# A change to a kernel

A Trainium2 kernel in Tile. Each change is traced through the code before it is run; then its result is given, and at the end why.

## The inputs

From the reference program:

~~~python
D_MODEL = 2048
BATCH = 1
SEQ = 256
DEPTH = 2
N_HEADS = 16
HEAD_DIM = 128
N_KV_HEADS = 4
Q_GROUP = N_HEADS // N_KV_HEADS
ATT_WIDTH = N_HEADS * HEAD_DIM
KV_WIDTH = N_KV_HEADS * HEAD_DIM
MOBA_BLOCK = 256
MOBA_TOPK = 3
Q_CHUNK = 128
SWA_WINDOW = 128
SWA_BLOCK = 128
NUM_BUCKETS = 32
MAX_DISTANCE = 128
D_FF = 5504
CONV_WIDTH = 3
N_A_LAYERS = DEPTH // 2
N_B_LAYERS = DEPTH - N_A_LAYERS
ALPHA = (2.0 * DEPTH) ** 0.25
BETA = (8.0 * DEPTH) ** -0.25
LN_EPS = 1e-5
NEG = -1e30
kernel_name = "yoco_moba_swa_convffn_deepnorm"
_drawn_inputs = setup_inputs
def setup_inputs(seed: int = 0) -> dict:
    key = jax.random.key(seed)
    ks = jax.random.split(key, 16)
    f32 = jnp.float32
    nrm = lambda k, shape, s: jax.random.normal(k, shape, f32) * s
    x = nrm(ks[0], (BATCH, SEQ, D_MODEL), 1.0)
    rel_bias = nrm(ks[1], (NUM_BUCKETS, N_HEADS), 0.5)
    qkv_scale = jnp.concatenate([jnp.ones((2 * ATT_WIDTH,), f32), jnp.full((ATT_WIDTH,), BETA, f32)])
    moba_w_qkv = nrm(ks[2], (N_A_LAYERS, D_MODEL, 3 * ATT_WIDTH), D_MODEL ** -0.5) * qkv_scale
    moba_w_o = nrm(ks[3], (N_A_LAYERS, ATT_WIDTH, D_MODEL), BETA * ATT_WIDTH ** -0.5)
    kv_scale = jnp.concatenate([jnp.ones((KV_WIDTH,), f32), jnp.full((KV_WIDTH,), BETA, f32)])
    swa_w_kv = nrm(ks[4], (D_MODEL, 2 * KV_WIDTH), D_MODEL ** -0.5) * kv_scale
    swa_w_q = nrm(ks[5], (N_B_LAYERS, D_MODEL, ATT_WIDTH), D_MODEL ** -0.5)
    swa_sinks = nrm(ks[6], (N_B_LAYERS, N_HEADS), 1.0)
    swa_w_o = nrm(ks[7], (N_B_LAYERS, ATT_WIDTH, D_MODEL), BETA * ATT_WIDTH ** -0.5)
    ffn_w_up = nrm(ks[8], (DEPTH, D_MODEL, 2 * D_FF), D_MODEL ** -0.5)
    ffn_conv_w = nrm(ks[9], (DEPTH, CONV_WIDTH, 2 * D_FF), CONV_WIDTH ** -0.5)
    ffn_conv_b = nrm(ks[10], (DEPTH, 2 * D_FF), 0.01)
    ffn_w_down = nrm(ks[11], (DEPTH, D_FF, D_MODEL), BETA * D_FF ** -0.5)
    ln_g = 1.0 + nrm(ks[12], (DEPTH, 2, D_MODEL), 0.02)
    ln_b = nrm(ks[13], (DEPTH, 2, D_MODEL), 0.02)
    return {"x": x, "rel_bias": rel_bias, "moba_w_qkv": moba_w_qkv, "moba_w_o": moba_w_o,
            "swa_w_kv": swa_w_kv, "swa_w_q": swa_w_q, "swa_sinks": swa_sinks, "swa_w_o": swa_w_o,
            "ffn_w_up": ffn_w_up, "ffn_conv_w": ffn_conv_w, "ffn_conv_b": ffn_conv_b,
            "ffn_w_down": ffn_w_down, "ln_g": ln_g, "ln_b": ln_b}
def setup_inputs(seed=0):
    import zlib
    import numpy as np
    out = dict(_drawn_inputs(seed))
    spreads = {}
    factors = {'swa_sinks': 25.728, 'ffn_conv_b': 8.0, 'rel_bias': 2.822, 'swa_w_q': 2.747}
    for name, (base, spread) in spreads.items():
        noise = np.random.default_rng([zlib.crc32(name.encode()), seed]).standard_normal(out[name].shape)
        drawn = base * np.exp(spread * noise) if base else spread * noise
        out[name] = __import__('jax').numpy.asarray(drawn.astype(out[name].dtype))
    for name, factor in factors.items():
        out[name] = (out[name] * factor).astype(out[name].dtype)
    return out
~~~

## The kernel

This version passes the check below. Parts that the changes do not touch are left out, as marked.

~~~python
import math
from contextlib import ExitStack
from itertools import cycle
import numpy as np
import concourse.bass as bass
import concourse.tile as tile
from concourse import mybir
from concourse.masks import make_identity
from concourse._compat import with_exitstack
F32 = mybir.dt.float32
F32R = mybir.dt.float32r
AF = mybir.ActivationFunctionType
ALU = mybir.AluOpType
AX = mybir.AxisListType
P = 128
T = 256
D = 2048
KB = D // P
NH = 16
KVH = 4
GRP = NH // KVH
DFF = 5504
FT = DFF // P
NCH = D // 512
NBUCKET = 32
MAXD = 128
SWA = 128
ALPHA = math.sqrt(2.0)
EPS = 1e-5
NEG = -1e30
SCALE = P ** -0.5
UL = 384
RAW_FIRST = 5
RAW_BUFS = 7
DMA_SCRATCH = 4096
HALF_BUFS = 4
AHEAD = HALF_BUFS - 1
HW = 1024
SHIFT = 8
PAD = 64
LINE = 8
SPARE = 4
WARM = 18
MEASURE = ((36, 38), (4, 3))
ENDING = 4
COLS = 2 * (((0, 4), (4, 8), (8, 12), (12, 16)),)
WINDOW_BLOCKS = 2 * (HALF_BUFS + SPARE)
WINDOW = WINDOW_BLOCKS // 2
OPENING = 4
TURNS = 12
TWO_ORDER = [(k, c) for k in range(12) for c in range(2)] + [(k, c) for c in range(2) for k in range(12, KB)]
QUADS = ((16, 12, 6, 6), (16, 12, 6, 0))
LEAD = ((7, 1), (7, 1))
TRAIL = (11, 4)
WO_LEAD = [(k, c) for c in range(2) for k in range(8, 12)] + [(k, 0) for k in range(12, 14)]
WO_MID = [(14, 0), (15, 0)]
WO_LAST = [(k, 1) for k in range(12, 16)]
S_EARLY = 8
S_DIRECT = 3
S_HELD = 4
SUM_AT = {3: 0, 1: 1, 2: 2, 4: 3}
TWO_QUADS = ((0, 1, 6, 2, 4, 5, 7, 3), (5, 4, 0, 1, 2, 3))
SUMS_AHEAD = (0, 1)
SUMS_AT = {8: 0, 9: 1, 10: 2, 11: 3, 12: 4, 13: 5}
QUAD_LIST = [(l, n, j) for l in range(2) for n in range(4) for j in range(QUADS[l][n] // 2)]
DOWN_QUADS = [[q for q in QUAD_LIST if q[0] == l and q[1] < 2] for l in range(2)]
WO_QUADS = [[(l, 2, j) for j in range(QUADS[l][2] // 2)] for l in range(2)]
def quad_halves(l, n):
    if n >= 2:
        return wo_halves(QUADS[l][n])
    q = QUADS[l][n]
    plain = [(k, c) for c in range(2) for k in range(2 * q, FT)]
    two = lambda *b: ("w", *b, *(plain.pop(0) for _ in range(2 - len(b))))
    order = [two() for _ in range(LEAD[l][n])]
    tight = max(q - (len(plain) - (n * (WINDOW_BLOCKS + 2 * TRAIL[l]) or 6)) // 2, 0)
    for i, j in enumerate(j for j in TWO_QUADS[n] if 2 * j < q):
        for x in range(2):
            a, b = (4 * j + 2 * x, 0), (4 * j + 2 * x + 1, 0)
            sums = [("t", j, 2 * x), ("t", j, 2 * x + 1)]
            if i < tight - (0 if x else q // 2):
                order += [sums[0], two(a, b), sums[1]]
            else:
                order += [sums[0], two(a), sums[1], two(b)]
        order.append(two((4 * j + 1, 1), (4 * j + 3, 1)))
    return order + [two() for _ in range(len(plain) // 2)]
def wo_halves(q):
    halves = lambda bs: [("w", *bs[i:i + 2]) for i in range(0, len(bs), 2)]
    if q == 6:
        order = halves([(2 * p + 1, c) for c in range(2) for p in range(q)] + [(12, 0), (13, 0)])
        for i, j in enumerate((2, 0, 1)):
            t = [("t", j, x) for x in range(4)]
            order += t[:2] + halves([(4 * j, 0), (4 * j + 2, 0)]) + t[2:] + (halves(WO_MID) if i == 0 else [])
# ... lines 93 to 97 left out
    order = halves(WO_LEAD)
    sums, others = [("t", j, i) for j in range(len(q) // 2) for i in range(4)], halves(mid)
    while sums:
        order += [sums.pop(0)] + others[:1]
        others = others[1:]
    return order + others + halves(WO_LAST)
def raw_halves(l, n):
    return [h[1:] for h in quad_halves(l, n) if h[0] == "w"]
@with_exitstack
def trunk(ctx: ExitStack, tc: tile.TileContext, wst, wq, xT_in, x_in, relb, umask, sinks, conv_in, ln_g, ln_b, out):
    nc = tc.nc
    ctx.enter_context(tc.manual_schedule())
    const = ctx.enter_context(tc.tile_pool(name="const", bufs=1))
    stat = ctx.enter_context(tc.tile_pool(name="stat", bufs=4))
    big = ctx.enter_context(tc.tile_pool(name="big", bufs=1))
    wpool = ctx.enter_context(tc.tile_pool(name="wpool", bufs=RAW_BUFS))
    spool = ctx.enter_context(tc.tile_pool(name="spool", bufs=HALF_BUFS))
    psum = ctx.enter_context(tc.tile_pool(name="psum", bufs=4, space=bass.MemoryType.PSUM))
    dram = ctx.enter_context(tc.tile_pool(name="dram", bufs=1, space=bass.MemoryType.DRAM))
    gbp = ctx.enter_context(tc.tile_pool(name="gbp", bufs=1))
    tsum = {q: dram.tile([4, P, HW], F32, name=f"t{i}") for i, q in enumerate(QUAD_LIST)}
    source, used = [], iter(range(wst.shape[0]))
    def next_halves(width, shift=0):
        return [(wst[next(used)], shift) for _ in range(width * D // (P * HW))]
    def next_quads(l, n):
        return [(tsum[l, n, h[1]][h[2]] if h[0] == "t" else wst[next(used)], 0) for h in quad_halves(l, n)]
    for l, width in enumerate((D, KVH * P)):
        if QUADS[l][3]:
            source += next_halves(D // 2) + next_halves(D, SHIFT) + next_quads(l, 3) + next_halves(D, SHIFT)
        else:
            source += next_halves(width) + next_halves((2 * D, KVH * P + D)[l], SHIFT)
        source += next_quads(l, 2) + next_halves(D // 2) if QUADS[l][2] else next_halves(D)
        source += next_halves(2 * DFF, SHIFT) + next_quads(l, 0) + next_quads(l, 1)
    source, shifts = zip(*source)
    n_halves = len(source)
    raws, halves, aside = {}, {}, {}
    todo = {"load": 0, "high": 0, "low": 0}
    reach, placed = {}, {}
    def pieces(u):
        return (slice(0, HW // 2), slice(HW // 2, HW)) if u < RAW_FIRST else (slice(0, HW),)
    def load_weights(behind=None):
        u = todo["load"]
        if u < n_halves:
            raws[u] = wpool.tile([P, HW], F32, name="raw")
            for j, c in enumerate(pieces(u)):
                nc.sync.dma_start(raws[u][:, c], source[u][:, c])
                if behind:
                    behind(j)
            todo["load"] += 1
    def home(tile, j):
        return [tile[:, k:k + 2, :].rearrange("p a b -> p (a b)") for k in (4 * j, 4 * j + 2)]
    def high_upto(i, behind=None):
        while todo["high"] <= min(i, n_halves - 1):
# ... lines 151 to 153 left out
            else:
                wh = spool.tile([P, HW], F32R, name="wh")
                wl = spool.tile([P, HW + PAD], F32R, name="wl")[:, shifts[s]:shifts[s] + HW]
            halves[s] = placed[s] = (wh, wl)
            for j, c in enumerate(pieces(s)):
                nc.scalar.activation(wh[:, c], raws[s][:, c], AF.Copy)
                if len(pieces(s)) > 1:
                    low_piece(s, c)
                if behind:
                    behind(j)
            todo["high"] += 1
    def low_piece(s, c):
        wh, wl = placed[s]
        nc.vector.tensor_tensor(out=wl[:, c], in0=raws[s][:, c], in1=wh[:, c].bitcast(F32), op=ALU.subtract)
    def split_upto(i, behind=None):
        while todo["low"] <= min(i, n_halves - 1):
            s = todo["low"]
            high_upto(s, behind)
            if len(pieces(s)) == 1:
                low_piece(s, slice(0, HW))
            placed.pop(s)
            raws.pop(s)
            load_weights()
            todo["low"] += 1
    slot = {"now": 0}
    before, behind, between_splits, ahead_of_splits = {}, {}, [], {}
    def at(n, f, *a, first=False):
        fs = before.setdefault(slot["now"] + n, [])
        fs.insert(0 if first else len(fs), (f, a))
    def soon(n, f, *a):
        ahead_of_splits.setdefault(slot["now"] + n, []).append((f, a))
    def pe_at(n, f, *a):
        behind.setdefault(slot["now"] + n, []).append((f, a))
    def run(agenda):
        for n in sorted(n for n in agenda if n <= slot["now"]):
            for f, a in agenda.pop(n):
                f(*a)
    def step():
        run(behind)
        slot["now"] += 1
    nexth = {"i": 0}
    def take(ahead=AHEAD):
# ... lines 196 to 198 left out
        if i in reach:
            run(before)
        upto = max(i + ahead, reach.get(i, 0))
        if between_splits:
            high_upto(upto)
# ... lines 204 to 207 left out
    big.tile([P, LINE], F32, name="gap")
    xT = big.tile([P, KB, 2 * T], F32R, name="xT")
    res = big.tile([P, 2, D], F32, name="res")
    st = big.tile([P, NH, 2 * T], F32R, name="st")
    def load_input():
        xc = res.rearrange("p t (a c) -> p (t a) c", c=T)
        def load_x(k, n=2, queue=nc.sync):
            queue.dma_start(xc[:, k:k + n], xT_in[:, k:k + n, :])
        def split_x(k, n=2):
            ks = slice(k, k + n)
            nc.scalar.activation(xT[:, ks, 0:T], xc[:, ks], AF.Copy)
            nc.vector.tensor_tensor(out=xT[:, ks, T:2 * T], in0=xc[:, ks], in1=xT[:, ks, 0:T].bitcast(F32),
                                    op=ALU.subtract)
        load_weights(lambda j: load_x(j, 1, nc.scalar))
        for u in range(1, RAW_FIRST):
            load_weights()
# ... lines 224 to 237 left out
    def load_residual(t):
        nc.sync.dma_start(res[:, t, :], x_in[t * P:(t + 1) * P, :])
    for t in range(2):
        at(84 + 6 * t, load_residual, t)
    ident = const.tile([P, P], F32, name="ident")
    make_identity(nc, ident)
    warm = psum.tile([P, 512], F32, name="at")
    for _ in range(WARM):
        nc.tensor.transpose(warm[:, 0:P], ident, ident)
    few = const.tile([P, 56], F32, name="few")
# ... lines 248 to 253 left out
    sk = const.tile([P, NH], F32, name="sk")
    nsk = const.tile([P, NH], F32, name="nsk")
    def load_sinks():
        nc.sync.dma_start(sk, bass.AP(tensor=sinks.tensor, offset=sinks.offset, ap=[[0, P], [1, NH]]))
    at(98, load_sinks)
    def sum_weights(q, i):
        w, t = wq[QUAD_LIST.index(q)], tsum[q]
        def add(o, a):
            nc.gpsimd.dma_start(o, a, accum_op=ALU.add, max_dma_last_dim=8 * HW)
        if i < 4:
            nc.sync.dma_start(t[i], w[(0, 1, 1, 2)[i]])
        elif i < 6:
            add(t[i - 4], w[3])
        else:
            add(t[i - 4], t[(0, 2)[i - 6]])
    def plan_sums(quads, n0, period):
        for j, q in enumerate(quads):
            for i, m in ((0, 0), (1, 2), (4, 4), (2, 5), (5, 6), (3, 8), (6, 9), (7, 13)):
                at(n0 + int(j * period + m), sum_weights, q, i)
    def sums_at_end(q):
        for n, i in enumerate((0, 1, 4, 2, 5, 3, 6, 7)):
            at(1 + n, sum_weights, q, i)
    def load_bias(bias, l, h0, h1):
        (nc.gpsimd if l else nc.sync).dma_start(bias[:, h0:h1, :], relb[:, h0:h1, :])
    def mask_bias(bias, mask, h0, h1):
        b = bias[:, h0:h1, :]
        nc.vector.scalar_tensor_tensor(b, b, 1 / SCALE, mask.to_broadcast([P, h1 - h0, 2 * P]), op0=ALU.mult, op1=ALU.add)
    def cols(w, j):
        return w[:, j * P:(j + 1) * P]
    def ws_unit(acc):
        o = acc[:, 0:T]
        def high(wh, k, j, stop=False):
            nc.tensor.matmul(acc, cols(wh, j), xT[:, k, :], start=(k == 0), stop=stop)
        def low(wl, k, j):
            nc.tensor.matmul(o, cols(wl, j), xT[:, k, 0:T], start=False, stop=False)
# ... lines 289 to 303 left out
        def row(n, first):
            o, moving = (acc[:, 0:T], slice(0, T)) if n else (acc, slice(0, 2 * T))
            for k in range(KB):
                nc.tensor.matmul(o, cols(pair[k // 8][n], k % 8), xT[:, k, moving], start=(first and k == 0),
                                 stop=(not first and k == KB - 1), skip_group_check=True)
# ... lines 309 to 319 left out
        def high(u, t, ks):
            part = lambda a: a.rearrange("p (s t c) -> p s t c", s=2, t=2)[:, :, t, :]
            for k in ks:
                nc.tensor.matmul(part(accs[u]), cols(pair[u][k // 8][0], k % 8), part(xT[:, k, :]),
                                 start=(t == 0 and k == 0), stop=False)
# ... lines 325 to 340 left out
        def __init__(self, src, nk):
            self.src, self.nk, self.half, self.pos = src, nk, None, 0
        def block(self, ahead=AHEAD):
            if self.pos % 2 == 0:
                self.half = take(ahead)
            j = self.pos % 2
            self.pos += 1
            return [w[:, j * 512:(j + 1) * 512] for w in self.half]
        def mm(self, acc, k, t, wh, wl, first=0):
            sh = self.src(k)[:, t * P:(t + 1) * P]
            sl = self.src(k)[:, T + t * P:T + (t + 1) * P]
            nc.tensor.matmul(acc, sh, wh, start=(k == first), stop=False)
            nc.tensor.matmul(acc, sh, wl, start=False, stop=False)
            nc.tensor.matmul(acc, sl, wh, start=False, stop=(k == self.nk - 1))
# ... lines 355 to 390 left out
    def acc_tile():
        return psum.tile([P, 512], F32, name="acc")
    def minus(out, a, b):
        nc.vector.tensor_tensor(out=out, in0=a, in1=b, op=ALU.subtract)
    def by_block(a):
        return a.rearrange("p (a b) -> p a b", b=P)
    def four_sums(f, out):
        nc.vector.tensor_tensor(out=by_block(out[:, 0:T]), in0=by_block(f[:, 0, :]), in1=f[:, :, P:T], op=ALU.subtract)
        s = lambda i: out[:, i * P:(i + 1) * P]
        minus(s(2), s(1), f[:, 0, 0:P])
        nc.vector.tensor_tensor(out=s(3), in0=f[:, 1, 0:P], in1=s(2), op=ALU.add)
    def pair_sums(y, f, sm, a, b):
        def whole():
            z = y.bitcast(F32)
            nc.vector.tensor_tensor(out=f, in0=z[:, :, 0:T], in1=z[:, :, T:2 * T], op=ALU.add)
        def combine():
            four_sums(f, sm)
        return whole, combine, lambda: split_four(sm, a, b)
    def split_four(sm, a, b):
        nc.scalar.activation(a, by_block(sm), AF.Copy)
        minus(b, by_block(sm), a.bitcast(F32))
    def scale_shift():
        return [gbp.tile([P, D], F32, name=f"gb{i}") for i in range(2)]
    def two_chunks(l, which, n, src, quad_sums, fold, measure, at_end, scratch, at_half={}):
        order = quad_halves(l, which)
        if which == 1:
            order = order[:-WINDOW]
        place = lambda k, t: (src(k)[:, t * P:(t + 1) * P], src(k)[:, T + t * P:T + (t + 1) * P])
        total = lambda p, i: tuple(a[:, SUM_AT[i], :] for a in quad_sums(p))
        def products(h):
            if h[0] == "t":
                two = tuple(enumerate((2 * h[1], 2 * h[1] + 1)))
                name, i = (("s1", 1), ("s3", 3), ("s2", 2), ((0, 1), 0))[h[2]]
                return [(name, total(p, i) if i else place(2 * p + 1, 1), x) for x, p in two]
            out = []
            for j, (k, c) in enumerate(h[1:]):
                if k >= 2 * QUADS[l][which]:
                    out += [((c, t), place(k, t), j) for t in range(2)]
                elif k % 2 == 0:
# ... lines 430 to 435 left out
        steps = [products(h) for h in order]
        last = {key: hx for hx, ps in enumerate(steps) for key, _, _ in ps}
        if which == 1:
            last[1, 0] = last[1, 1] = None
        left = {key: sum(key == k for ps in steps for k, _, _ in ps) for key in last}
        banks, begun = {}, set()
        def bank(key):
            if key not in banks:
                banks[key] = acc_tile() if isinstance(key, tuple) else psum.tile([P, 512], F32, name="at")
            return banks[key]
        def chain(at_once):
            w = [scratch()[:, i * 512:(i + 1) * 512] for i in range(3)]
            at(0, nc.scalar.activation, w[0], banks["a"], AF.Copy)
            for m, (name, op, i, j, c, t) in enumerate((("s2", ALU.add, 1, 0, 0, 0), ("s3", ALU.add, 2, 1, 0, 1),
                                                        ("s1", ALU.subtract, 1, 1, 1, 0),
                                                        ("s1", ALU.subtract, 2, 2, 1, 1))):
                m, later = (m, 0) if at_once else (2 * m, 1)
                at(m, combine_banks, w[i], banks[name], w[j], op)
                at(m + later, fold, n + c, t, w[0 if name == "s2" else i])
        def evac(n, t, acc):
            fold(n, t, acc)
            if measure:
                measure(n, t)
        def combine_banks(o, a, b, op):
            nc.vector.tensor_tensor(out=o, in0=a, in1=b, op=op)
        quads_end = max(last[k] for k in ("a", "s1", "s2", "s3"))
        first_end = max(last[0, t] for t in range(2))
        ready = first_end <= quads_end + 3
        close = which == 1 and len(steps) <= quads_end + 8
        for hx, ps in enumerate(steps):
            for f in at_half.get(hx, ()):
                f()
            wh, wl = take()
            for key, a, j in ps:
                left[key] -= 1
                c = slice(j * 512, (j + 1) * 512)
                stop = left[key] == 0 and last[key] is not None
                nc.tensor.matmul(bank(key), a[0], wh[:, c], start=key not in begun, stop=False)
                nc.tensor.matmul(bank(key), a[0], wl[:, c], start=False, stop=False)
                nc.tensor.matmul(bank(key), a[1], wh[:, c], start=False, stop=stop)
                begun.add(key)
            step()
            if ready and hx == max(first_end, quads_end):
                for t in range(2):
                    at(0, fold, n, t, banks[0, t])
                chain(True)
                for t in range(2):
                    if measure and at_end:
                        at(MEASURE[l][0] + t if which == 0 else 4, measure, n, t)
            if not ready and hx == quads_end:
                chain(close)
            if not ready and hx == first_end:
                for t in range(2):
                    at(0 if close else max(9 - (first_end - quads_end), t), evac, n, t, banks[0, t])
        return [banks[1, t] for t in range(2)]
    def project_out(src, nk, li, homes, preload, turnover=None, paired=None, early_sums=None, wo_sums=None, src_pair=None, direct=None, held=()):
# ... lines 492 to 494 left out
        if paired is not None:
            n_here = sum(len(quad_halves(l, n)) for n in range(2))
        elif QUADS[l][2]:
            n_here = len(quad_halves(l, 2)) + nk
        w0 = nexth["i"] + n_here - WINDOW
        n0 = w0 + WINDOW
        after = homes is not None
        aside.update({w0 + j: (xT, j) for j in range(SPARE)})
        def settle():
            ring, h = homes()
            aside.update({w0 - len(ring) + j: x for j, x in enumerate(ring) if x})
            aside.update({w0 + SPARE + j: h[j] for j in range(4)})
            aside.update({n0 + 4: h[4], n0 + 5: h[5], n0 + 6: h[0], n0 + 7: h[1]})
            first = w0 - len(ring) - AHEAD
            for i in range(first, w0 + 3):
                reach[i] = i + min(AHEAD + (i - first) * 3 // 5, len(ring) - 1)
            for i, s in enumerate((4, 6, 7, 9, 11, 12, 13), w0 - 4):
                reach[i] = min(max(reach[i], w0 + s), n0 + 5)
        stats = stat.tile([P, 2, NCH + 1, 6], F32, name="stats", bufs=1, padded_shape=[P, 2, NCH + 1, 8])
        opened = set()
        def load_gb():
            for i, a in enumerate((ln_g, ln_b)):
                nc.gpsimd.dma_start(gb[i], bass.AP(tensor=a.tensor, offset=a.offset + li * D, ap=[[0, P], [1, D]]))
        def load_gb_piece(n, i):
            a, c = (ln_g, ln_b)[i], slice(n * 512, (n + 1) * 512)
            nc.sync.dma_start(gb[i][:, c], bass.AP(tensor=a.tensor, offset=a.offset + li * D + n * 512,
                                                   ap=[[0, P], [1, 512]]))
        def add(out, a, b):
            nc.vector.tensor_tensor(out=out, in0=a, in1=b, op=ALU.add)
        ag, rs = {}, {}
        if not after:
            ms = stat.tile([P, 6], F32R, name="ms", bufs=1)
            parts = stat.tile([P, 6, 12], F32R, name="parts", bufs=1)
            as_rows = dram.tile([6, (NCH - 1) * 512], F32, name="rows")
            rank, third = [], []
        def fold(n, t, acc):
            z = res[:, t, n * 512:(n + 1) * 512]
            if (n, t) not in opened:
                opened.add((n, t))
                nc.vector.scalar_tensor_tensor(z, z, ALPHA, acc, op0=ALU.mult, op1=ALU.add)
            else:
                add(z, acc, z)
        def measure(n, t):
            nc.vector.bn_stats(stats[:, t, n, :], res[:, t, n * 512:(n + 1) * 512])
        def evac(n, t, acc):
            fold(n, t, acc)
            measure(n, t)
        def sums(p):
            return pair_sums(src_pair(p), paired[:, 0:2 * T].rearrange("p (a b) -> p a b", b=T),
                             paired[:, 2 * T:2 * T + 512], *quad_sums(p))
        def split_sums(p):
            a, b = (xT[:, 2 * p + i:2 * p + 4:2, :] for i in range(2))
            f = early_sums[p // 4][:, p % 4 * 512:(p % 4 + 2) * 512].rearrange("p (a b) -> p a b", b=512)
            nc.scalar.activation(a, f, AF.Copy)
            minus(b, f, a.bitcast(F32))
        def quad_sums(p):
            if wo_sums:
                return wo_sums(p)
            if p < S_EARLY:
                return by_block(xT[:, 2 * p, :]), by_block(xT[:, 2 * p + 1, :])
            if p < first_late:
                return direct(p)
            i = p - first_late if p < first_late + 4 else p - first_late - 2
            s, o = late_sums[i // 2], i % 2 * 1024
            return by_block(s[:, o:o + 512]), by_block(s[:, o + 512:o + 1024])
        def both_chunks(n, which, scratch, at_half={}):
            return two_chunks(l, which, n, src, quad_sums, fold, measure, after or not n, scratch, at_half)
        def moments(t):
            ag[t] = next(ring["ag"])
            nc.vector.bn_aggr(ag[t], stats[:, t, 0:NCH if after or not t else NCH + 1, :])
            sd = next(ring["sd"])
            nc.scalar.activation(sd, ag[t][:, 1:2], AF.Sqrt, bias=eps, scale=1.0)
            if t and after:
                nc.scalar.activation(junk, eps, preload)
            rs[t] = next(ring["rs"])
            return sd
        def norm(t, c):
            cs = slice(c[0] * P, c[1] * P)
            z = res[:, t, cs]
            nc.vector.scalar_tensor_tensor(z, z, ag[t][:, 0:1], gb[0][:, cs], op0=ALU.subtract, op1=ALU.mult)
            nc.vector.scalar_tensor_tensor(z, z, rs[t], gb[1][:, cs], op0=ALU.mult, op1=ALU.add)
            if not after:
                nc.sync.dma_start(out[t * P:(t + 1) * P, cs], z)
        def row_parts():
            sg = few[:, 0:24].rearrange("p (i c) -> p i c", i=2)
            for i, a in enumerate((ln_g, ln_b)):
                nc.gpsimd.dma_start(sg[:, i, :], bass.AP(tensor=a.tensor, offset=a.offset + li * D,
                                                         ap=[[12, P], [1, 12]]))
# ... lines 583 to 590 left out
        def rows():
            nc.gpsimd.dma_start(paired[0:6, 0:(NCH - 1) * 512], as_rows)
            for c, w in ((0, 1024), (1024, 512)):
                rank.append(wpool.tile([P, HW], F32R, name="raw")[0:6, 0:w])
                nc.scalar.activation(rank[-1], paired[0:6, c:c + w], AF.Copy)
        def scaled(n):
            z = res[:, 1, n * 512:(n + 1) * 512]
            nc.vector.tensor_tensor(out=z, in0=z, in1=gb[0][:, n * 512:(n + 1) * 512], op=ALU.mult)
        def last_piece(i):
            z = res[:, 1, (NCH - 1) * 512:]
            if i == 0:
                add(z, accs[1], z)
            else:
                add(z[:, 256:], accs[2][:, 0:256], z[:, 256:])
            nc.vector.bn_stats(stats[:, 1, NCH - 1 + i, :], z[:, i * 256:(i + 1) * 256])
        def centre(half):
            z = slice(D - 512 + half * 256, D - 256 + half * 256)
            nc.vector.scalar_tensor_tensor(res[:, 1, z], res[:, 1, z], ag[1][:, 0:1], gb[0][:, z],
                                           op0=ALU.subtract, op1=ALU.mult)
        def split_third():
            z = res[:, 1, 2 * 512:3 * 512]
            hl = wpool.tile([P, HW], F32R, name="raw")
            one = wpool.tile([P, HW], F32R, name="raw")[:, 0:P]
            third.extend((one, hl[:, 0:512], hl[:, 512:]))
            nc.scalar.activation(one, ident, AF.Copy)
            nc.scalar.activation(third[1], z, AF.Copy)
            minus(third[2], z, third[1].bitcast(F32))
        def finish(sd):
            part = lambda n, c=slice(0, 512): res[:, 1, n * 512:(n + 1) * 512][:, c]
            halves_of = (slice(0, 256), slice(256, 512))
            def store(n, c=slice(0, 512)):
                nc.sync.dma_start(out[P:2 * P, n * 512:(n + 1) * 512][:, c], part(n, c))
            def last_chunk(c):
                z = part(NCH - 1, c)
                nc.vector.scalar_tensor_tensor(z, z, rs[1], gb[1][:, D - 512:][:, c], op0=ALU.mult, op1=ALU.add)
                store(NCH - 1, c)
# ... lines 627 to 630 left out
            sums = [psum.tile([P, 512], F32, name="at") for n in range(NCH - 1)]
# ... lines 632 to 638 left out
            pt = psum.tile([P, 512], F32, name="at")
            nc.tensor.transpose(pt[0:6, 0:P], ms.bitcast(F32), ident)
            msT = wpool.tile([P, HW], F32R, name="raw")[0:6, 0:P]
# ... lines 642 to 654 left out
        def turn(t, c):
            k0, k1 = c
            w = (k1 - k0) * P
            pt = psum.tile([P, 512], F32, name="at")
            for k in range(k0, k1):
                nc.tensor.transpose(pt[:, (k - k0) * P:(k - k0 + 1) * P], res[:, t, k * P:(k + 1) * P], ident)
            pt = pt[:, 0:w].rearrange("p (a b) -> p a b", b=P)
            nc.scalar.activation(xT[:, k0:k1, t * P:(t + 1) * P], pt, AF.Copy)
            return pt
        def low(t, c, pt):
            ks = slice(*c)
            nc.vector.tensor_tensor(out=xT[:, ks, T + t * P:T + (t + 1) * P], in0=pt,
                                    in1=xT[:, ks, t * P:(t + 1) * P].bitcast(F32), op=ALU.subtract)
        def late(t, i):
            last = i == WINDOW - 1
            if t == 0 and not after and i == WINDOW // 2:
                for s in range(2):
                    measure(NCH - 2, s)
                for n in range(NCH - 1):
                    scaled(n)
                split_third()
            if t == 0 and last:
                evac(NCH - 1, 0, accs[0])
                sd = moments(0)
# ... lines 679 to 681 left out
                if not after:
                    rows()
            if t == 1 and after:
                first = 3 if paired is None else 4
                if first <= i < first + 4:
                    c = COLS[0][i - first]
                    low(0, c, turn(0, c))
                if 5 <= i < 7:
                    high_upto(n0 + i + 1)
            if t == 1 and last:
                if after:
                    evac(NCH - 1, 1, accs[1])
                else:
                    last_piece(1)
                sd = moments(1)
                if after:
                    nc.vector.reciprocal(rs[1], sd)
                else:
                    finish(sd)
        if paired is not None:
            first_late = S_EARLY + S_DIRECT
            late_sums = [gbp.tile([P, D], F32R, name=f"gb{1 - i}") for i in range(2)]
            gb = scale_shift()
            both = quad_halves(l, 0) + quad_halves(l, 1)
            last_of = lambda p0, p1=FT, m=1: max(i for i, h in enumerate(both) if i < len(quad_halves(l, 0)) or m
                                                 if (h[0] == "t" and p0 // 2 == h[1] and p1 < FT) or h[0] == "w" and
                                                 any(p0 <= k // 2 < min(p1, QUADS[l][i >= len(quad_halves(l, 0))])
                                                     for k, _ in h[1:]))
            quads_end = last_of(0)
            for n in range(NCH):
                if after:
                    at(last_of(0) + 1 + 2 * n, load_gb_piece, n, 1)
                    at(last_of(first_late + 2) + 5 + 4 * n, load_gb_piece, n, 0)
                else:
                    for i in range(2):
                        at(quads_end - 4 + 2 * n + i, load_gb_piece, n, i)
            for i, p in ((1, 4), (2, 6), (4, 0), (5, 2)):
                at(i, split_sums, p)
            for i, n in enumerate((3, 4, 6, 7)):
                at(n, split_four, held[i], *quad_sums(first_late + i))
            for p in range(first_late + 4, QUADS[l][0]):
                for i, f in enumerate(sums(p)):
                    at(last_of(p - 2, p - 1, 0) + 2 + i, f)
            accs = both_chunks(0, 0, lambda: paired)
            for t in range(2):
                at(0, fold, 1, t, accs[t])
                at(MEASURE[l][1] + 3 * t, measure, 1, t)
            if after:
                settle()
            if not after:
                at(40, row_parts)
            accs = both_chunks(2, 1, lambda: paired)
            nc.scalar.activation(junk, eps, AF.Sqrt)
            if not after:
                accs.append(acc_tile())
            else:
                sums_at_end(WO_QUADS[1][0])
            mv.tilewise(accs, nk - WINDOW_BLOCKS, WINDOW_BLOCKS, late, None if after else lambda: last_piece(0))
            return lambda c: norm(1, c), (lambda c: turn(1, c), lambda c, pt: low(1, c, pt))
        gb = scale_shift()
        if QUADS[l][2]:
            quads_end = max(i for i, h in enumerate(quad_halves(l, 2)) if h[0] == "t" or h[1][0] < 2 * QUADS[l][2])
            for i in range(2 * NCH):
                at(quads_end + AHEAD + 1 + i, load_gb_piece, i // 2, i % 2)
            accs = both_chunks(0, 2, lambda: turnover.work.rearrange("p a b -> p (a b)"), {16: (turnover, settle)})
            for t in range(2):
                at(4, evac, 1, t, accs[t])
        else:
            load_gb()
        for n in range(2 if QUADS[l][2] else 0, NCH):
            accs = [acc_tile(), acc_tile()]
            if n == 1 and turnover:
                turnover()
            if n == 1 and after:
                settle()
            if n < NCH - 1:
# ... lines 758 to 760 left out
            else:
                nc.scalar.activation(junk, eps, AF.Sqrt)
                sums_at_end(DOWN_QUADS[l][SUMS_AHEAD[l]])
                mv.chunk(accs, late=late)
        return lambda c: norm(1, c), (lambda c: turn(1, c), lambda c, pt: low(1, c, pt))
    def closing(l, h):
        return h == NH - 1 or (l == 0 and h == NH // 2 - 1)
    def attention(pool, l, h, q, vt, k, bias, oT, pair):
        at_tile = lambda: psum.tile([P, 512], F32, name="at")
# ... lines 770 to 772 left out
        S = {}
        tiles = ((0, slice(0, P)), (1, slice(P, 3 * P)))
        def three(o, a, b, stop=True):
            for i, j in ((0, 0), (1, 0), (0, 1)):
                nc.tensor.matmul(o, a[i], b[j], start=(i == j), stop=(stop and j == 1))
        def scores():
            S["ps"] = ps = at_tile()
            nc.tensor.matmul(ps[:, 0:P], qT[:, 0:P], kT[:, 0:P], start=True, stop=True)
            three(ps[:, P:3 * P], (qs[:, 0, :], qs[:, 1, :]), (ks[:, 0, :], ks[:, 1, :]))
        def logits():
            S["L"] = L = pool.tile([P, 3 * P], F32, name="L", bufs=2)
            for t, c in tiles:
                nc.vector.tensor_tensor_reduce(L[:, c], S["ps"][:, c], bias[:, h, (1 - t) * P:2 * P], -SCALE,
                                               nsk[:, h:h + 1] if l else -NEG, ALU.add, ALU.min, nm[:, t:t + 1])
        def exponentials():
            L = S["L"]
# ... lines 789 to 799 left out
        def normalise():
            L = S["L"]
            for t, c in tiles:
                nc.scalar.activation(L[:, c], L[:, c], AF.Copy, scale=rs[:, t:t + 1])
        def transposes():
            S["pt"], L = at_tile(), S["L"]
            pt = S["pt"]
            for j in range(3):
                nc.tensor.transpose(pt[:, j * P:(j + 1) * P], L[:, j * P:(j + 1) * P], ident)
        def probabilities():
            pt = S["pt"]
            if l:
                if h % 2 == 0:
                    pair["p"] = pool.tile([P, 2, 2, 3 * P], F32R, name="PS", bufs=1)
# ... lines 814 to 816 left out
            else:
                S["p"] = o = pool.tile([P, 2, T], F32R, name="PS", bufs=2)
                S["p1"] = p1 = pool.tile([P, P], F32, name="P1", bufs=2)
                nc.scalar.activation(o[:, 0, :], pt[:, 0:T], AF.Copy)
                minus(o[:, 1, :], pt[:, 0:T], o[:, 0, :].bitcast(F32))
                nc.scalar.activation(p1, pt[:, T:T + P], AF.Copy)
        def values():
            S["po"] = po = at_tile()
            if l:
                part = lambda c: [pair["p"][:, i, :, c] for i in range(2)]
                three(po.rearrange("p (g c) -> p g c", g=2), vt[0:2], part(slice(0, T)), False)
                for i, j in ((0, 0), (1, 0), (0, 1)):
                    nc.tensor.matmul(po.rearrange("p (g c) -> p g c", g=2)[:, :, P:T], vt[2 + i], part(slice(T, 3 * P))[j],
                                     start=False, stop=(j == 1))
            else:
                three(po[:, 0:T], vt[0:2], [S["p"][:, i, :] for i in range(2)], False)
                nc.tensor.matmul(po[:, P:T], vt[2], S["p1"], start=False, stop=True)
        def outputs():
            po, n = S["po"][:, 0:(1 + l) * T].rearrange("p (g c) -> p g c", g=1 + l), slice(h - l, h + 1)
            nc.scalar.activation(oT[:, n, 0:T], po, AF.Copy)
            minus(oT[:, n, T:2 * T], po, oT[:, n, 0:T].bitcast(F32))
            if l and pair["sums"]:
                pair["sums"](po)
        turned, valued = (5, 6) if closing(l, h) else (4, (8, 6)[l])
# ... lines 841 to 845 left out
        pe_at(turned, transposes)
        (soon if any(closing(l, h + i) for i in range(3)) else at)(turned + 1, probabilities)
        if l == 0 or h % 2:
            pe_at(valued, values)
            at(valued + 1, outputs)
    def layer_attention(l, rest, stage, turnover):
        oT = st
        kept = []
        if l:
# ... lines 855 to 862 left out
            def early(t, i):
                if t == 0 and i == 5:
                    pts = [turn(c[j]) for j in range(2)]
                    low(c[0], pts[0])
                    norm(c[3])
                    low(c[1], pts[1])
                if t == 0 and i == 7:
                    low(c[2], turn(c[2]))
                if t == 1 and i == 1:
                    low(c[3], turn(c[3]))
                if t == 1 and i < HALF_BUFS:
                    split_upto(n0 + 8 + i)
            kept = [acc_tile(), acc_tile()]
            Moving(lambda k: xT[:, k, :], KB).chunk(kept, early=early)
        pool = stage(f"att{l}")
        bias = pool.tile([P, NH, 2 * P], F32, name="bias", bufs=1)
        mask = pool.tile([P, D], F32, name="xs", bufs=1)[:, None, 0:2 * P]
        at(2, (nc.sync, nc.gpsimd)[l].dma_start, mask[:, 0, :], umask[l])
        plan_sums([(l, 3, j) for j in (2, 0, 1) if 2 * j < QUADS[l][3]], 8, 13)
        plan_sums(WO_QUADS[l][l:] + [(l, 0, j) for j in range(SUMS_AHEAD[l])], (62, 2)[l], 14)
        if l == 0:
# ... lines 884 to 890 left out
        def v_group(accs=None):
            if not accs:
                accs = [acc_tile(), acc_tile()]
                Moving(lambda k: xT[:, k, :], KB).chunk(accs)
            return v_evac(accs)
# ... lines 896 to 910 left out
        def v_tiles():
            names = (("vh0", F32R), ("vl0", F32R)) + ((("vh1", F32R), ("vl1", F32R)) if l else (("v1", F32),))
            return [pool.tile([P, 512], dt, name=name, bufs=1 if l else 2) for name, dt in names]
        def v_evac(accs):
            vt = v_tiles()
            def evac():
                for t in range(2):
                    nc.scalar.activation(vt[2 * t], accs[t], AF.Copy)
                    if l or t == 0:
                        minus(vt[2 * t + 1], accs[t], vt[2 * t].bitcast(F32))
            at(0, evac)
            return vt
        def v_quads():
            opened, vts = set(), [v_tiles() for c in range(2)]
            def put(c, t, a):
                vh, vl, v1 = vts[c - 2]
                o = v1 if t else res[:, 1, (c - 2) * 512:(c - 1) * 512]
                if (c, t) not in opened:
                    opened.add((c, t))
                    nc.scalar.activation(o, a, AF.Copy)
                    return
                nc.vector.tensor_tensor(out=o, in0=a, in1=o, op=ALU.add)
                if t == 0:
                    at(c - 1, split_v, vh, vl, o)
            def split_v(vh, vl, o):
                nc.scalar.activation(vh, o, AF.Copy)
                minus(vl, o, vh.bitcast(F32))
# ... lines 938 to 943 left out
        def sum_scratch():
            w = pool.tile([P, 1024], F32, name="fs", bufs=1)
            return w[:, 0:512].rearrange("p (a b) -> p a b", b=T), w[:, 512:]
        def sum_values(p):
            if not places:
                places.extend(gbp.tile([P, D], F32R, name=f"gb{i}") for i in range(2))
            if p == 4:
                places.append(pool.tile([P, D], F32R, name="xs", bufs=1))
            f, sm = sum_scratch()
            return pair_sums(xT[:, 2 * p:2 * p + 2, :], f, sm, *value_sums(p))
        def value_sums(p):
            a = places[p // 2][:, p % 2 * 1024:(p % 2 + 1) * 1024]
            return by_block(a[:, 0:512]), by_block(a[:, 512:])
        def wo_sums(p):
            a = homes[p // 2][:, p % 2 * 1024:(p % 2 + 1) * 1024]
            return by_block(a[:, 0:512]), by_block(a[:, 512:])
        def sum_heads(h):
            if h == 8:
                homes.extend(gbp.tile([P, D], F32R, name=f"gb{i}") for i in range(2))
            if h == 12:
                homes.append(pool.tile([P, D], F32R, name="xs", bufs=1))
            p = SUMS_AT.get(h)
            if p is not None:
                f, sm = sum_scratch()
                for i, step in enumerate(pair_sums(oT[:, 2 * p:2 * p + 2, :], f, sm, *wo_sums(p))):
                    at(6 + i, step)
        def sum_outputs(p):
            if p >= QUADS[l][2]:
                return None
            if p % 2 == 0:
                homes.append(pool.tile([P, D], F32R, name="xs", bufs=1) if p == 4 else
                             gbp.tile([P, D], F32R, name=f"gb{p // 2}"))
            def both_heads(po):
                f, sm = sum_scratch()
                _, combine, split = pair_sums(None, f, sm, *wo_sums(p))
                nc.scalar.activation(f, po, AF.Copy)
                at(1, combine)
                at(2, split)
            return both_heads
        def feat_unit(name, bufs, split, last=False):
            acc = acc_tile()
            ws_unit(acc)
            o = pool.tile([P, T], F32, name=name, bufs=bufs)
            parts = pool.tile([P, 2, split.stop - split.start], F32R, name=name + "s", bufs=bufs)
            def evac():
                nc.scalar.activation(o, acc[:, T:2 * T], AF.Copy)
                nc.vector.tensor_tensor(out=o, in0=acc[:, 0:T], in1=o, op=ALU.add)
                if split.start:
                    nc.vector.tensor_copy(parts[:, 0, :], o[:, split])
                    low()
            def low():
                minus(parts[:, 1, :], o[:, split], parts[:, 0, :].bitcast(F32))
            def high():
                nc.scalar.activation(parts[:, 0, :], o[:, split], AF.Copy)
                low()
# ... lines 999 to 1029 left out
    class FeedForward:
        def __init__(self, l, stage):
            self.l, self.stage = l, stage
        def __call__(self):
            self.pool = pool = self.stage(f"ffn{self.l}")
            self.up = pool.tile([P, FT - NH, 2 * T], F32R, name="up", bufs=1)
            self.cw = pool.tile([P, FT, 2, 4], F32, name="cw", bufs=1)
            self.work = pool.tile([P, 6, T], F32, name="work", bufs=1)
            self.turn = [0, 1, 0]
            nc.gpsimd.dma_start(self.cw, conv_in[self.l])
        def homes(self):
            x, h = ([(tile, j) for j in range(n)] for tile, n in ((xT, SPARE), (self.up, 6)))
            return x + h[:4] + HALF_BUFS * [None] + h[4:], h
        def place(self, n):
            self.turn[n] ^= 1
            return self.work[:, 2 * n + self.turn[n], :]
        def block(self, k):
            return st[:, k, :] if k < NH else self.up[:, k - NH, :]
        def pair(self, p):
            return st[:, 2 * p:2 * p + 2, :] if 2 * p < NH else self.up[:, 2 * p - NH:2 * p - NH + 2, :]
        def direct(self, p):
            d = 4 * (p - S_EARLY)
            b = st[:, 2 * d:2 * d + 8:2, :] if d < NH // 2 else self.up[:, 2 * d - NH:2 * d - NH + 8:2, :]
            return b[:, :, P:2 * P], b[:, :, T + P:2 * T]
        def run(self, rest):
# ... lines 1055 to 1060 left out
            def between(i):
                if i == OPENING - 1:
                    low(cc[0], turn(cc[0]))
                    norm(cc[3])
                if OPENING <= i < OPENING + 3:
                    c = cc[i - OPENING + 1]
                    low(c, turn(c))
                    if i > OPENING:
                        split_upto(n0 + i + 1)
            def conv(i, s, acc, c):
                w = self.cw[:, i, s, :]
                h = self.place(0)
                nc.scalar.activation(h, acc[:, T:2 * T], AF.Copy)
                nc.vector.tensor_tensor(out=h, in0=acc[:, 0:T], in1=h, op=ALU.add)
                nc.vector.tensor_scalar(c, h, w[:, 2:3], w[:, 3:4], op0=ALU.mult, op1=ALU.add)
                nc.vector.scalar_tensor_tensor(c[:, 1:T], h[:, 0:T - 1], w[:, 1:2], c[:, 1:T], op0=ALU.mult, op1=ALU.add)
                nc.vector.scalar_tensor_tensor(c[:, 2:T], h[:, 0:T - 2], w[:, 0:1], c[:, 2:T], op0=ALU.mult, op1=ALU.add)
            def gate(i, g, v):
                nc.vector.tensor_tensor(out=g, in0=g, in1=v, op=ALU.mult)
            def store(i, g):
                b = self.block(i)
                nc.scalar.activation(b[:, 0:T], g, AF.Copy)
                nc.vector.tensor_tensor(out=b[:, T:2 * T], in0=g, in1=b[:, 0:T].bitcast(F32), op=ALU.subtract)
            cs, early, held = {}, [], []
            def sums(p):
                if not early:
                    early.extend(scale_shift())
                four_sums(self.work[:, 2:4, :], early[p // 4][:, p % 4 * 512:(p % 4 + 1) * 512])
            def more_sums(p):
                sm = psum.tile([P, 512], F32, name="at")
                four_sums(self.work[:, 2:4, :], sm)
                if p < S_EARLY + S_DIRECT - 1:
                    at(1, split_four, sm, *self.direct(p))
                    return
                held.append(sm)
                if p == S_EARLY + S_DIRECT:
                    at(1, split_four, held.pop(0), *self.direct(p - 1))
# ... lines 1098 to 1113 left out
            def opened(u):
                after(u, accs[u])
                if u < 2:
                    split_upto(n0 + 2 * OPENING + 2 * u + 1)
# ... lines 1118 to 1132 left out
    with ExitStack() as held:
        def stage(name):
            held.close()
            return held.enter_context(tc.tile_pool(name=name, bufs=2))
# ... lines 1137 to 1140 left out
def _bucket(d):
    n = np.maximum(d, 0)
    me = NBUCKET // 2
    nf = np.maximum(n, 1).astype(np.float32)
    large = me + (np.log(nf / np.float32(me)) / np.float32(math.log(MAXD / me)) * np.float32(NBUCKET - me)).astype(np.int32)
    return np.where(n < me, n, np.minimum(large, NBUCKET - 1))
def _distance():
    return P + np.arange(P)[:, None] - np.arange(2 * P)
def _masks():
    d = _distance()
    return np.stack([np.where(m, 0.0, NEG) for m in (d >= 0, (d >= 0) & (d < SWA))]).astype(np.float32)
def _by_distance(rel_bias):
    return rel_bias[_bucket(_distance())].transpose(0, 2, 1)
def _still(w):
    k, n = w.shape
    return w.reshape(2, k // P // 2, P, n // P, P).transpose(3, 0, 2, 1, 4).reshape(n // P, 2, P, HW)
def _moving(w):
    k, n = w.shape
    b = w.reshape(k // P, P, n // 512, 512).transpose(2, 0, 1, 3).reshape(-1, 2, P, 512)
    return b.transpose(0, 2, 1, 3).reshape(-1, P, HW)
def _moving_two(w):
    b = w.reshape(KB, P, 2, 512)
    return np.stack([b[k, :, c] for k, c in TWO_ORDER]).reshape(-1, 2, P, 512).transpose(0, 2, 1, 3).reshape(-1, P, HW)
def _paired(w, l, n):
    b = w.reshape(-1, P, 2, 512)
    seq = np.stack([b[k, :, c] for h in raw_halves(l, n) for k, c in h])
    return seq.reshape(-1, 2, P, 512).transpose(0, 2, 1, 3).reshape(-1, P, HW)
def _quads(w_down, w_o, w_v):
    def block(l, n, k, c):
        w, c = ((w_down[l], c), (w_down[l], 2 + c), (w_o[l], c), (w_v, 2 + c))[n]
        return w[k * P:(k + 1) * P, c * 512:(c + 1) * 512]
    def half(l, n, j, i, c):
        return np.concatenate([block(l, n, 4 * j + 2 * x + i, c) for x in range(2)], 1)
    return np.stack([np.stack([half(*q, i, c) for i, c in ((0, 0), (1, 1), (1, 0), (0, 1))]) for q in QUAD_LIST])
# ... lines 1175 to 1184 left out
    def ffn(l):
        up = w_up[l]
        parts.append(np.stack([_still(up[:, :DFF]), _still(up[:, DFF:])], 1).reshape(-1, P, HW))
        for n in range(2):
            parts.append(_paired(w_down[l][:, n * 1024:(n + 1) * 1024], l, n))
    def wo(l, w):
        if QUADS[l][2]:
            parts.append(_paired(w[:, 0:1024], l, 2))
            parts.append(_moving(w[:, 1024:]))
        else:
            parts.append(_moving(w))
# ... lines 1196 to 1203 left out
def kernel(**inputs):
# ... lines 1205 to 1225 left out
    for name, v in host.items():
        v = np.ascontiguousarray(v)
        arrays[f"in_{name}_dram"] = v
        ap[name] = nc.dram_tensor(f"in_{name}_dram", v.shape, mybir.dt.from_np(v.dtype), kind="ExternalInput").ap()
    o = nc.dram_tensor("out_0_dram", (T, D), F32, kind="ExternalOutput").ap()
# ... lines 1231 to 1236 left out
~~~

## The check

Each version is built for the chip and then run in the instruction-level simulator with its race detector on. The run must end, and the outputs must be finite and agree with the reference within bounds. A version can fail by a data race, a semaphore race, a deadlock, NaN or inf, wrong values, a read of memory that it has not written, or a refusal by the build. The simulator fills memory that was never written with NaN and refuses most reads of bytes that still belong to an earlier tile. Tile gives a tile its slot at its first write; tiles of one tag take their slots in the order in which the code first writes them, while other ready work may be reordered; a deadlock over slots is found when the kernel is built. The race detector takes semaphore waits and drains, with what follows from them, as order. Queue order serves between TensorE's matmuls and transposes, except in the row-tile case below; on another engine it does not order a compute instruction's write after an earlier compute instruction's read, whatever the distance. It also counts as data races, when nothing orders them, two engines on one PSUM bank and 32-partition quadrant, reads included; two matmuls from different row tiles of one tiling mode into one bank and quadrant; and two Pool instructions in which different Q7 cores both read or both write the same 16 partitions, the cores being counted from each operand's start partition. A wait on an engine's compute instruction covers its earlier compute instructions. Most reads of SBUF or PSUM bytes last written under another tensor's name are refused, padding included.

## Change 1, to the kernel above

~~~diff
--- before.py
+++ after.py
@@ -49,8 +49,8 @@
 OPENING = 4
 TURNS = 12
 TWO_ORDER = [(k, c) for k in range(12) for c in range(2)] + [(k, c) for c in range(2) for k in range(12, KB)]
-QUADS = ((16, 12, 6, 6), (16, 12, 6, 0))
-LEAD = ((7, 1), (7, 1))
+QUADS = ((18, 12, 6, 6), (18, 12, 6, 0))
+LEAD = ((5, 3), (5, 3))
 TRAIL = (11, 4)
 WO_LEAD = [(k, c) for c in range(2) for k in range(8, 12)] + [(k, 0) for k in range(12, 14)]
 WO_MID = [(14, 0), (15, 0)]
@@ -59,7 +59,9 @@
 S_DIRECT = 3
 S_HELD = 4
 SUM_AT = {3: 0, 1: 1, 2: 2, 4: 3}
-TWO_QUADS = ((0, 1, 6, 2, 4, 5, 7, 3), (5, 4, 0, 1, 2, 3))
+LATE_HOMES = (0, 1, 2, 3, 2, 1, 3)
+LATE_SUMS = ((15, 6, 2), (16, 6, 8), (17, 7, 2))
+TWO_QUADS = ((0, 6, 1, 2, 7, 4, 5, 8, 3), (5, 4, 0, 1, 2, 3))
 SUMS_AHEAD = (0, 1)
 SUMS_AT = {8: 0, 9: 1, 10: 2, 11: 3, 12: 4, 13: 5}
 QUAD_LIST = [(l, n, j) for l in range(2) for n in range(4) for j in range(QUADS[l][n] // 2)]
@@ -554,7 +556,7 @@
                 return by_block(xT[:, 2 * p, :]), by_block(xT[:, 2 * p + 1, :])
             if p < first_late:
                 return direct(p)
-            i = p - first_late if p < first_late + 4 else p - first_late - 2
+            i = LATE_HOMES[p - first_late]
             s, o = late_sums[i // 2], i % 2 * 1024
             return by_block(s[:, o:o + 512]), by_block(s[:, o + 512:o + 1024])
         def both_chunks(n, which, scratch, at_half={}):
@@ -703,10 +705,11 @@
             late_sums = [gbp.tile([P, D], F32R, name=f"gb{1 - i}") for i in range(2)]
             gb = scale_shift()
             both = quad_halves(l, 0) + quad_halves(l, 1)
-            last_of = lambda p0, p1=FT, m=1: max(i for i, h in enumerate(both) if i < len(quad_halves(l, 0)) or m
-                                                 if (h[0] == "t" and p0 // 2 == h[1] and p1 < FT) or h[0] == "w" and
-                                                 any(p0 <= k // 2 < min(p1, QUADS[l][i >= len(quad_halves(l, 0))])
-                                                     for k, _ in h[1:]))
+            last_of = lambda p0, p1=FT: max(i for i, h in enumerate(both) if h[0] == "w" and
+                                            any(p0 <= k // 2 < min(p1, QUADS[l][i >= len(quad_halves(l, 0))])
+                                                for k, _ in h[1:]))
+            last_of_quads = lambda j: max(i for i, h in enumerate(quad_halves(l, 0)) if
+                                          (h[1] == j if h[0] == "t" else any(k // 4 == j for k, _ in h[1:])))
             quads_end = last_of(0)
             for n in range(NCH):
                 if after:
@@ -715,13 +718,13 @@
                 else:
                     for i in range(2):
                         at(quads_end - 4 + 2 * n + i, load_gb_piece, n, i)
-            for i, p in ((1, 4), (2, 6), (4, 0), (5, 2)):
+            for i, p in ((1, 4), (2, 6), (3, 0), (6, 2)):
                 at(i, split_sums, p)
-            for i, n in enumerate((3, 4, 6, 7)):
+            for i, n in enumerate((3, 4, 5, 7)):
                 at(n, split_four, held[i], *quad_sums(first_late + i))
-            for p in range(first_late + 4, QUADS[l][0]):
+            for p, j, n in LATE_SUMS:
                 for i, f in enumerate(sums(p)):
-                    at(last_of(p - 2, p - 1, 0) + 2 + i, f)
+                    at(last_of_quads(j) + n + 2 * i, f)
             accs = both_chunks(0, 0, lambda: paired)
             for t in range(2):
                 at(0, fold, 1, t, accs[t])
~~~

### Trace

1. Hunks in order.
 - `QUADS` first entry goes 16 → 18 in both layers, and `LEAD` (7,1) → (5,3). This alters the half order, the weight packing on the host and the `tsum` tiles in DRAM.
 - New `LATE_HOMES` and `LATE_SUMS`; `TWO_QUADS[0]` becomes a 9-entry order.
 - `quad_sums`: late pairs p = 11..17 index `LATE_HOMES`, landing in `late_sums` (tags gb1, gb0).
 - `last_of` loses its "t" clause; `last_of_quads` is new.
 - `split_sums` slots: p=0 from 4 to 3, p=2 from 5 to 6.
 - `split_four` slots: (3,4,6,7) becomes (3,4,5,7).
 - The late sums run at `last_of_quads(j) + n + 2*i`.

2. Half order for n=0. `plain` has 7 × 2 = 14 blocks; LEAD uses 10 and leaves 4. `tight` = 18 - (4-6)//2 = 19. x=0 asks i < 10 and x=1 asks i < 19, so all nine quads are tight at 7 halves each. The total is 5 + 63 + 2 = 70 (it was 7 + 57 + 3 = 67). Quad starts: j0 5, j6 12, j1 19, j2 26, j7 33, j4 40, j5 47, j8 54, j3 61; the last quad ends at 67. Host packing calls the same `quad_halves` through `raw_halves`, so both sides count alike.

3. Half order for n=1. `plain` has 38 blocks and LEAD 3 leaves 32. Layer 0: `tight` = 12 - (32-38)//2 = 15, all tight, 3 + 42 + 16 = 61. Layer 1: `tight` = 12 - 4 = 8, four loose first halves, 3 + 46 + 12 = 61. Both were 61 before. The last 16 blocks are k = 27..42 of c=1, which is what `mv.tilewise(accs, nk - WINDOW_BLOCKS, ...)` expects. In layer 0 the quads sit two halves later relative to the window.

4. Do the reused late homes get overwritten too early? p=15 takes home 2 from p=13 (quad 6, last half 18): writes at 20, 22, 24; quad 7 first reads at 33. p=16 takes home 1 from p=12 (quad 6): 26, 28, 30; quad 8 reads at 54. p=17 takes home 3 from p=14 (quad 7, last half 39): 41, 43, 45; read at 54. The scratch `paired` is passed between them in sequence: 20–24, 26–30, 41–45, and `chain` starts at 68. Home 0 belongs to p=11 alone, and n=1 needs it again. All of these hold.

5. Do the gains and shifts displace `late_sums` too soon? In layer 0, `last_of(13)` is quad 8's last "w" half, 60, so gb0 loads begin at 65, after the last reader of homes 2 and 3. gb1 loads follow `last_of(0)`, past the n=1 quads. In layer 1 both tags load from slot 114; quad 5, the n=1 user of home 0, comes first in `TWO_QUADS[1]`. The removed "t" clause was inactive when p1 = FT, so these numbers do not depend on it.

6. PSUM tag "at", four banks. The held tiles are freed by `split_four` at 3, 4, 5, 7. The new banks are first written from half 5 on: s1 at 5, then s3 at 7 and s2 at 8; the "a" product lies in left-out lines. The four releases precede the fourth allocation at 8 in code order. `chain` starts at 68 and ends at 71, and n=1 reaches its first quad at 70 + 3 = 73. This much is consistent.

7. Tags gb0 and gb1, one buffer each, at the opening slots. Who owns them before `late_sums`? `early.extend(scale_shift())` makes early[0] = gb0 and early[1] = gb1, filled by `sums(p)` at `early[p // 4]`. They are read by `split_sums`: `f = early_sums[p // 4][...]`. The call that passes `early_sums` is left out, but the indexing agrees with `early`.
 - early[1] (gb1): p=4 at slot 1, p=6 at slot 2.
 - early[0] (gb0): p=0 at slot 3, p=2 at slot 6.
 `late_sums = [gbp.tile([P, D], F32R, name=f"gb{1 - i}") for i in range(2)]` gives late_sums[0] = gb1 and late_sums[1] = gb0.

8. First writes of `late_sums`. i=0: p=11, home 0, gb1, slot 3. i=1: p=12, home 1, gb1, slot 4. Both follow slots 1 and 2, so gb1 is free by then. i=2: p=13, home 2, `s = late_sums[2 // 2]` = gb0, slot 5. But gb0 still has `split_sums(2)` to come at slot 6. Formerly p=2 ran at 5 and p=13 at 6; the change inverts them.

9. Can that inversion be harmless? The different columns do not help: gb0 is one buffer of [P, D], and a new tile of the tag gets its slot only after the old tile's accessors are done. `run` walks `sorted(...)`, so even if slots 5 and 6 fall due together, slot 5 is emitted first. At slot 5, `split_four` issues `nc.scalar.activation(a, ...)` into late_sums[1]; it must wait for the release of early[0]. That release needs `nc.scalar.activation(a, f, AF.Copy)` and `minus(b, f, ...)` of `split_sums(2)`, emitted later on the same ScalarE queue and on VectorE. The Trainium skill's PSUM page calls the ScalarE and VectorE queues strict FIFO, so a queued waiting activation cannot let the later one pass.

10. Could the scheduler hoist `split_sums(2)`? It depends only on early[0] and on xT blocks 4..7, so its operands would be ready. `tc.manual_schedule()` is entered, however, and the whole `at`/`soon`/`pe_at` machinery fixes an order by slot; a reorder would be the only escape. Keeping the code's order, the first write of late_sums[1] and the release of early[0] wait on each other.

11. Remaining places. `plan_sums` for the extra down quad and the staging in `high_upto` are partly left out, as is the `homes` argument, so the effect of step 3's two-half shift on weights staged in xT cannot be settled. Sources of p=16 and 17 are blocks 32..35 of `up`; `direct` writes only even blocks up to 22, so they are intact at 26 and 41.

12. Weighing. The reused homes, counts and bank order close. The gb0 inversion of steps 8 and 9 occurs in layer 0, the first layer to run, and needs no unlucky timing. Expected result: the build finds a slot deadlock, with p=13's split at slot 5 waiting for gb0 and p=2's read at slot 6 queued behind it. The remaining doubt is a scheduler that hoists the ready read.

Verdict before the run: it deadlocks (chance of passing: 12 in 100).

### Result

The version deadlocked.

~~~text
DeadlockException: Deadlock detected!
Tile gb0_8555 (needed by I-8676, InstActivation from kernel.py::412) is waiting for a slot of tag 'gb0' (without tag= or offset=, a tile's tag is its name) of pool 'gbp' (bufs=1); all of that tag's slots are held by gb0_4161.
Tile at_8708 (needed by I-8709, InstMatmult from kernel.py::475) is waiting for a slot of tag 'at' (without tag= or offset=, a tile's tag is its name) of pool 'psum' (bufs=4); all of that tag's slots are held by at_6995, at_7213, at_8678, at_8693.
Tile raw_8689 (needed by I-8690, InstDMACopy from kernel.py::145) is waiting for a slot of tag 'raw' (without tag= or offset=, a tile's tag is its name) of pool 'wpool' (bufs=7); all of that tag's slots are held by raw_8534, raw_8562, raw_8588, raw_8610, raw_8630, raw_8654, raw_8674.
If the tiles on a line above must be live at the same time, raise bufs= for their tag or give some of them another tag.
  line 1234, in kernel: with tile.TileContext(nc) as tc:
~~~

## Trying a fix

Steps 8 and 9 found it. The gb0 line names their wait: I-8676, the activation at line 412 in split_four, wants gb0_8555 while gb0_4161 keeps the only buffer. The at_8708 and raw_8689 lines, also full, are what likely queued behind that wait.

~~~diff
--- before.py
+++ after.py
@@ -719,5 +719,5 @@
                     for i in range(2):
                         at(quads_end - 4 + 2 * n + i, load_gb_piece, n, i)
-            for i, p in ((1, 4), (2, 6), (3, 0), (6, 2)):
+            for i, p in ((1, 4), (2, 6), (3, 0), (5, 2)):
                 at(i, split_sums, p)
             for i, n in enumerate((3, 4, 5, 7)):
~~~

With p=2 back at slot 5, its loop still registers before the split_four loop, so the last read of the early gb0 tile is emitted before p=13 writes the late one. The releases at 3, 4, 5 and 7 still precede the fourth new bank's allocation at 8. The hidden risk is layer 0's second group of quads, two halves nearer the window, with weights staged into xT by left-out homes. Passing is likelier than not. Chance of passing: 71 in 100.

The patched version gave wrong values.

~~~text
output 0 (1, 256, 2048): relative error 3.382e-02 (under 2e-2 is asked for); farthest at (0, 54, 1740): -0.9480746984481812 for -0.5261114835739136
~~~

### A second try, on top of the first

The slot deadlock is gone, so the first cause held; wrong values that it hid now show. The message places no instruction: 3.382e-02 is the error, and column 1740 lies in the second group's last chunk. The likely source is layer 0's second group. Before the change its quads filled halves 1 to 42, with w0 at 53. `LEAD` 1 → 3 moves them to 3 to 44, while `settle` stages weights from `w0 - len(ring) - AHEAD`, which did not move. `TRAIL` asks for 11 halves between quads and window; 10 were left, now 8. A weight copied into a home before a later quad's read is emitted gives that matmul weights for operands, with no race. A repair must end the quads at 42 again. The ring is left out, so restoring `LEAD` there is safer; layer 1's down projection has no ring.

~~~diff
--- before.py
+++ after.py
@@ -51,5 +51,5 @@
 TWO_ORDER = [(k, c) for k in range(12) for c in range(2)] + [(k, c) for c in range(2) for k in range(12, KB)]
 QUADS = ((18, 12, 6, 6), (18, 12, 6, 0))
-LEAD = ((5, 3), (5, 3))
+LEAD = ((5, 1), (5, 3))
 TRAIL = (11, 4)
 WO_LEAD = [(k, c) for c in range(2) for k in range(8, 12)] + [(k, 0) for k in range(12, 14)]
~~~

Layer 0's second group is again 1 + 42 + 18 = 61 halves, its quads ending 11 before w0, and the host packs from the same list. Its first quad opens banks at 71 to 74, while chain releases its four by 71. Two doubts remain: the staging homes are left out, and the extra quad delays the planned weight sums, which are now wanted two halves sooner. A load before the last add would also give wrong values. Chance of passing: 57 in 100.

The patched version passed the check.

The run confirms the order of slots in the first try and that `LEAD` (5, 1) in layer 0 removes the wrong values; the patched version was not run on a chip. How they arose is a guess at left-out lines: the contents of `homes`, and that layer 1 has none. "A repair must end the quads at 42 again" is too strong: 43 was not tried, and `len(ring)` is not printed. The patches cure both faults for the check. The two-half later start of the second group's quads in layer 0 is given up; no quad is taken out, and all 18 pairs of the first group stay.

## Why change 1 failed

In a hand-ordered schedule, the first write of a tile waits until the buffer's old tile has had its last use. With `bufs=1`, that use has to be issued first where both are on one engine's queue. The kernel's `(5, 2)` before slot 6, where p = 13 was split, kept this order.

The wrong values follow a second rule. Tile orders the conflicting accesses to one tile as the code emits them. A weight copied into a home emitted ahead of a matmul that still wants the old block is taken as the block's new content, so the order is clean and the matmul reads weights. Which blocks the ring of layer 0's down projection uses is left out, so this is the likely mechanism, not a shown one; the run shows only that moving layer 0's quads back by two halves removes the error. A weight sum loaded before its last add was the other suspect. It fits less well: the last patch makes those loads two halves earlier, and the version passes. On that reading, before the change the single leading half kept the quads ahead of the staging.

On a chip. The build stops while the instructions are being ordered, so no program exists and nothing reaches a chip.

The trace in hindsight. The verdict was right. Step 8 decided it, and step 9 turned it into a wait without end. Of the trace's counts, the 70 and 61 halves, the quad starts 5 to 61 and the late homes' writes agree with the code. The chain start of 68 in steps 4 and 6 is probably one too late: `((0, 1), 0)` gives the fourth sum of every quad the key `(0, 1)`, so `first_end` is half 66, and whether half 67 writes one of the banks that `quads_end` counts stands in left-out lines. Little changes with it, since the late sums last use `paired` at 45. Step 7 rested on the left-out call that passes `early_sums`, and step 10 on how `manual_schedule` orders; the message bears both out, since no hoist happened.

Step 3 saw the two-half shift in layer 0, and step 11 left its effect open. The deadlock hid it, and the second run makes it the likely source of the wrong values. Step 11's doubt about `plan_sums` is met for the check: the patched version keeps the extra quad and passes. The first forecast named the shift as its hidden risk, but only the second try acted on it.

To carry over. When slots of a hand-ordered schedule are moved and a tag has one buffer, check for each buffer that the last read of the old tile is still issued before the first write of the new tile, going by the tag name and not by the columns used. When reads move later, check also what is staged over the blocks that they read: within one tile, a write emitted too early gives wrong values and not a deadlock.
